# A change to a kernel

A Trainium2 kernel in Tile. Each change is traced through the code before it is run; then its result is given, and at the end why.

## The inputs

From the reference program:

~~~python
D_MODEL = 2048
BATCH = 1
SEQ = 256
DEPTH = 1
MIX_WIDTH = D_MODEL
POOL_WIDTH = MIX_WIDTH // 2
RWKV_WIDTH = MIX_WIDTH - POOL_WIDTH
POOL_WINDOWS = (2, 4, 8, 16)
N_POOL_GROUPS = len(POOL_WINDOWS)
POOL_GROUP = POOL_WIDTH // N_POOL_GROUPS
HEAD_SIZE = 64
N_RWKV_HEADS = RWKV_WIDTH // HEAD_SIZE
D_DECAY_LORA = 64
D_AAA_LORA = 64
D_MV_LORA = 32
D_GATE_LORA = 160
D_FF = 4 * D_MODEL
D_PLE = 256
NORM_EPS = 1e-6
GN_EPS = 64e-5
SHIFT_WIDTH = 3 * RWKV_WIDTH + D_DECAY_LORA + D_AAA_LORA + D_GATE_LORA
IN_WIDTH = POOL_WIDTH + SHIFT_WIDTH
GLA_HEADS = 4
GLA_DK = D_MODEL // 16
GLA_DV = D_MODEL // 8
GLA_GATE_RANK = 16
GLA_GATE_TAU = 16.0
GLA_CHUNK = 64
CONV_WIDTH = 4
NSA_HEADS = 8
NSA_KV_HEADS = 2
NSA_GROUP = NSA_HEADS // NSA_KV_HEADS
NSA_HEAD_DIM = 128
CMP_BLOCK = 32
CMP_STRIDE = 16
CMP_HIDDEN = 128
SEL_BLOCK = 64
SEL_TOPK = 16
WINDOW = 512
Q_BLOCK = 128
D_FF_2 = -(-8 * D_MODEL // (3 * 256)) * 256
EPS = 1e-6
NEG = -1e30
GLA_QK = GLA_HEADS * GLA_DK
def setup_inputs(seed=0):
    out = dict(first_inputs(seed))
    for name, value in second_inputs(seed + 1).items():
        if name != "x":
            out[name + "_2"] = value
    return out
def setup_inputs(seed=0):
    import zlib
    import numpy as np
    out = dict(_drawn_inputs(seed))
    spreads = {}
    factors = {'attn_norm': 3.089,
     'k_k': 6.054,
     'gn_g': 6.863,
     'gn_b': 6.575,
     'mlp_norm': 2.685,
     'ple_norm': 174.383,
     'attn_norm_g_2': 4.241,
     'gla_gate_w2_2': 3.24,
     'gla_gate_b_2': 64.0,
     'gla_norm_g_2': 6.719,
     'nsa_q_norm_g_2': 8.0,
     'nsa_kc_norm_g_2': 200.0,
     'nsa_ks_norm_g_2': 26.646,
     'nsa_kw_norm_g_2': 23.585,
     'cmp_k_pos_2': 8.0,
     'cmp_v_pos_2': 22.983,
     'ffn_norm_g_2': 12.669}
    for name, (base, spread) in spreads.items():
        noise = np.random.default_rng([zlib.crc32(name.encode()), seed]).standard_normal(out[name].shape)
        drawn = base * np.exp(spread * noise) if base else spread * noise
        out[name] = __import__('jax').numpy.asarray(drawn.astype(out[name].dtype))
    for name, factor in factors.items():
        out[name] = (out[name] * factor).astype(out[name].dtype)
    return out
~~~

## The kernel

This version passes the check below. Parts that the changes do not touch are left out, as marked.

~~~python
import math
from contextlib import ExitStack
from functools import partial
import numpy as np
import concourse.bass as bass
import concourse.tile as tile
from concourse import mybir
F32 = mybir.dt.float32
F32R = mybir.dt.float32r
I32 = mybir.dt.int32
U8 = mybir.dt.uint8
AF = mybir.ActivationFunctionType
ALU = mybir.AluOpType
AX = mybir.AxisListType
PSUM = bass.MemoryType.PSUM
DRAM = bass.MemoryType.DRAM
T = 256
D = 2048
EPS = 1e-6
GN_EPS = 64e-5
KAPPA = math.exp(-0.5)
NEG = -1e30
def _constants():
# ... lines 24 to 26 left out
    same = (i[:, None] // 64 == i[None, :] // 64).astype(f)
    s, t = i[:, None] % 64, i[None, :] % 64
    scores = np.where(i[None, :] < 64, s < t, s <= t).astype(f)
    reset = np.tile((np.arange(T) % 64 != 0).astype(f), (128, 1))
# ... lines 31 to 36 left out
    return {
        "ident": ident, "same": same, "center": ident - same / 64, "scores": scores, "rows32": rows, "reset": reset,
        "inv": np.tile(inv, (128, 1)), "causal": causal, "cmp_ok": cmp_ok,
        "halves": (0.5 * ((i[:, None] % 32 == np.arange(30)) & (i[:, None] < 64))).astype(f), "ones": np.ones((128, 1), f),
    }
CONST = _constants()
LEVELS = (1, 2, 4, 8, 16, 32, 64)
def _masks():
    i = np.arange(128)
    s, t = i[:, None], i[None, :]
    out = []
    for m in LEVELS:
        out.append((s // (2 * m) == t // (2 * m)) & (s // m % 2 == 0) & (t // m % 2 == 1))
    return np.concatenate([x.astype(np.float32) for x in out], axis=1)
GLA_MASKS = _masks()
COLS = {}
_PARAMS = [
# ... lines 54 to 62 left out
NCOL = _off
COFF = {}
# ... lines 65 to 68 left out
NCONST = _off
def lay_a(w, nt):
    k, n = w.shape
    full = np.zeros((k, nt * 128), np.float32) if nt * 128 != n else w
    if nt * 128 != n:
        full[:, :n] = w
    return np.ascontiguousarray(full.reshape(k // 1024, 8, 128, nt, 128).transpose(3, 0, 2, 1, 4))
def lay_b(w):
    k, n = w.shape
    return np.ascontiguousarray(w.reshape(k // 256, 2, 128, n // 512, 512).transpose(3, 0, 2, 1, 4))
def col(v):
    v = np.asarray(v).reshape(-1)
    return v.reshape(-1, 128).T
def arrays_of(inputs):
    f = np.float32
    g = {k: np.asarray(v) for k, v in inputs.items()}
    x = g["x"][0]
    w = g["w_in"][0]
    zpad = np.zeros((D, 96), f)
    o = 1024
    parts = [w[:, o + 3072:o + 3200], w[:, o + 3200:o + 3328], np.concatenate([w[:, o + 3328:o + 3360], zpad], 1)]
# ... lines 90 to 93 left out
    a = {}
    a["xT"] = np.ascontiguousarray(x.T.reshape(4, 4, 128, T).transpose(0, 2, 1, 3))
    a["x"] = np.ascontiguousarray(x)
    a["w_in"] = lay_a(np.concatenate(parts, 1), 35)
    lora = np.zeros((8, 128, 384), f)
    lora[:, :64, :128] = g["w_up"][0].reshape(64, 8, 128).transpose(1, 0, 2)
    lora[:, 64:, :128] = g["a_up"][0].reshape(64, 8, 128).transpose(1, 0, 2)
    lora[:, :, 128:256] = g["g_up"][0][:128].reshape(128, 8, 128).transpose(1, 0, 2)
    lora[:, :32, 256:384] = g["g_up"][0][128:].reshape(32, 8, 128).transpose(1, 0, 2)
    a["lora"] = lora
    a["pool_w"] = np.ascontiguousarray(g["pool_w"][0].reshape(4, 2, 128, 256).transpose(0, 2, 1, 3))
    a["w_out"] = lay_b(g["w_out"][0])
    a["w_ffn_up"] = lay_b(g["w_ffn_up"][0])
    a["w_ffn_down"] = lay_b(g["w_ffn_down"][0])
    a["w_ple_gate"] = lay_b(g["w_ple_gate"][0])
    a["w_ple_proj"] = lay_b(g["w_ple_proj"][0])
    a["pT"] = np.ascontiguousarray(g["p"][0, 0].T.reshape(2, 128, T).transpose(1, 0, 2))
    a["final_norm"] = np.ascontiguousarray(g["final_norm"].reshape(1, D))
    v = g["w_in_2"][0]
    z16 = np.zeros((D, 16), f)
    z72 = np.zeros((D, 72), f)
    special = np.concatenate([v[:, 2048:2064], z16, v[:, 5648:5672], z72], 1)
    a["w_in_2a"] = lay_a(np.concatenate([special, v[:, 4112:4624], v[:, :2048]], 1), 21)
# ... lines 117 to 119 left out
    for n in ("k", "v"):
        a[f"cmp_{n}_w1"] = np.ascontiguousarray(g[f"cmp_{n}_w1_2"][0].reshape(4, 8, 128, 128).transpose(0, 2, 1, 3))
        a[f"cmp_{n}_w2"] = np.ascontiguousarray(g[f"cmp_{n}_w2_2"][0])
    a["w_out_2"] = lay_b(g["w_out_2"][0])
# ... lines 124 to 142 left out
def row(ap):
    return bass.AP(tensor=ap.tensor, offset=ap.offset, ap=[[0, 128], [1, ap.shape[-1]]])
class Kern:
    def __init__(self, tc, es, I):
        self.tc, self.nc, self.I, self.es = tc, tc.nc, I, es
        P = self.pool
# ... lines 149 to 155 left out
        self.fr = P("fr", 2, PSUM)
# ... lines 157 to 160 left out
    def pool(self, name, bufs, space=None, es=None):
        kw = {"space": space} if space is not None else {}
        return (es or self.es).enter_context(self.tc.tile_pool(name=name, bufs=bufs, **kw))
    def c(self, name):
        o, n = COFF[name]
        return self.cst[:, o:o + n]
    def p(self, name, j=0, n=1):
        o, _ = COLS[name]
        return self.cols[:, o + j:o + j + n]
    def rsqrt(self, pool, out, x, p0=0):
        nc = self.nc
        shape = [p0 + x.shape[0]] + list(x.shape[1:])
        t = pool.tile(shape, I32, name="rq_t", tag="rq_t" + str(shape), bufs=1)[p0:]
        b = pool.tile(shape, F32, name="rq_b", tag="rq_b" + str(shape), bufs=1)[p0:]
        y = out
        nc.vector.tensor_scalar(t, x.bitcast(I32), 1, None, op0=ALU.logical_shift_right)
        nc.vector.tensor_scalar(y.bitcast(I32), t, -1.0, float(0x5f3759df), op0=ALU.mult, op1=ALU.add)
        for _ in range(3):
            nc.vector.tensor_mul(b, y, y)
            nc.vector.scalar_tensor_tensor(b, b, -0.5, x, ALU.mult, ALU.mult)
            nc.vector.scalar_tensor_tensor(y, b, 1.5, y, ALU.add, ALU.mult)
    def head_rsqrt_sums(self, psum, pool, sq, same, guard):
        tag = "fr" if psum is self.fr else "ch"
        ps = psum.tile([128, 512], F32, name=tag, tag=tag)
        for t in range(2):
            self.mm(ps[:, 2 * t:2 * t + 2], sq[:, t * 128:(t + 1) * 128], same[:, ::64])
        r = pool.tile([128, 2, 2], F32, name="hr", tag="hr")
        m = pool.tile([128, 2, 2], F32, name="hm", tag="hm")
        guard(m, ps[:, :4].rearrange("p (t h) -> p t h", t=2))
        self.rsqrt(pool, r, m)
        return r
    def head_rsqrt_rows(self, psum, pool, r):
        nc = self.nc
        x = pool.tile([128, 2, 2, 64], F32, name="hx", tag="hx")
        nc.vector.tensor_copy(x, r.unsqueeze(3).to_broadcast([128, 2, 2, 64]))
        tag = "fr" if psum is self.fr else "ch"
        ps = psum.tile([128, 512], F32, name=tag, tag=tag)
        for t in range(2):
            nc.tensor.transpose(ps[:, t * 128:t * 128 + 128], x[:, t].rearrange("p h c -> p (h c)"), self.c("ident"))
        return ps[:, :T]
    def load(self, src, n=1024):
        r = self.raw.tile([128, 1024], F32, name="r", tag="r")[:, :n]
        self.nc.sync.dma_start(r, src)
        return r
    def stream(self, src):
        nc = self.nc
        r = self.pre.pop(0) if self.pre else self.load(src)
        h = self.hi.tile([128, 1024], F32R, name="h", tag="h")
        nc.scalar.copy(h, r)
        l = self.lo.tile([128, 1024], F32R, name="l", tag="l")
        self.turn += 1
        eng = nc.gpsimd if self.share and self.turn % self.share == 0 else nc.vector
        eng.tensor_sub(l, r, h.bitcast(F32))
        return h, l
    def split(self, hi, lo, src):
        self.nc.scalar.copy(hi, src)
        self.nc.vector.tensor_sub(lo, src, hi.bitcast(F32))
    def gemm_a(self, w, i, act, o=None):
        nc = self.nc
        if o is None:
            o = self.acc.tile([128, 512], F32, name="acc", tag="acc")[:, :T]
# ... lines 222 to 233 left out
    def act_pair(self):
        return [self.big.tile([128, 16, T], F32R, name="x" + p, tag="x" + p) for p in "hl"]
    def act_tiles(self):
        return [[x[:, k] for k in range(16)] for x in self.act_pair()]
    def quart_tile(self, part, dtype=F32):
        return self.quart.tile([128, 4, T], dtype, name="q" + part, tag="q" + part)
    def half_tiles(self, parts=2):
        out = [], []
        for _ in range(parts):
            for side, part in zip(out, "hl"):
                q = self.quart_tile(part, F32R)
                side += [q[:, k] for k in range(4)]
        return out
    def rstd_cols(self, pool, ss, n, eps):
        m = pool.tile(list(ss.shape), F32, name="ms", tag="ms", bufs=2)
        self.nc.vector.tensor_scalar(m, ss, 1.0 / n, eps, ALU.mult, ALU.add)
        r = pool.tile(list(ss.shape), F32, name="rs", tag="rs", bufs=2)
        self.rsqrt(pool, r, m)
        return r
    def rstd_rows(self, pool, r, ps=None):
        nc = self.nc
        ps = self.fr.tile([128, 512], F32, name="fr", tag="fr")
        for t in range(2):
            nc.tensor.transpose(ps[:, t * 128:(t + 1) * 128], r[:, t:t + 1].to_broadcast([128, 128]), self.c("ident"))
        rb = pool.tile([128, T], F32, name="rb", tag="rb")
        nc.vector.tensor_copy(rb, ps[:, :T])
        return rb
    def block1_in(self):
        nc, I = self.nc, self.I
        xh, xl = self.act_tiles()
        self.pre = []
        self.cols = self.const.tile([128, NCOL], F32, name="cols")
        self.cst = self.const.tile([128, NCONST], F32, name="cst")
        nc.scalar.dma_start(self.cols, I["cols"])
        raws = []
        zero = self.fp.tile([128, 512], F32, name="zero", tag="BKh")
        nc.vector.memset(zero, 0.0)
        warm = self.ch.tile([128, 512], F32, name="ch", tag="ch")
        for _ in range(7):
# ... lines 273 to 285 left out
    def block1_stats(self):
# ... lines 287 to 289 left out
        for q, r in enumerate(self.raws):
            sq = self.quart_tile("l")
            nc.scalar.activation(sq, r, AF.Square)
            part = self.fp.tile([128, T], F32, name="part", tag=("kk", "sq", "k2", "rkk")[q])
# ... lines 294 to 298 left out
        ps = self.fr.tile([128, 512], F32, name="fr", tag="fr")
# ... lines 300 to 303 left out
    def shifted(self, pool, ps, mu, tag, out=None, bufs=2):
        nc = self.nc
        z = pool.tile([128, T + 1], F32, name="z", tag="z_" + tag, bufs=bufs)
        F = self.fp
        nc.gpsimd.memset(z[:, 0:1], 0.0)
        nc.vector.tensor_mul(z[:, 1:], ps, self.rb)
        d = F.tile([128, T], F32, name="d", tag="zd")
        nc.gpsimd.tensor_sub(d, z[:, :T], z[:, 1:])
        if out is None:
            out = z[:, 1:]
        nc.vector.scalar_tensor_tensor(out, d, mu, z[:, 1:], ALU.mult, ALU.add)
        return out
    def mm(self, out, lhsT, rhs, start=True, stop=True):
        self.nc.tensor.matmul(out, lhsT, rhs, start=start, stop=stop)
    def first_tiles(self, w, n, act):
        nc = self.nc
        out = [self.acc.tile([128, 512], F32, name="acc", tag="acc")[:, :T] for _ in range(n)]
# ... lines 321 to 331 left out
    def rwkv_lora(self, act):
        nc, w = self.nc, self.I["w_in"]
        L = self.lp
        first = self.first_tiles(w, 3, act)
        self.block1_stats()
        wa = self.shifted(L, first[0], self.p("mu_wa"), "wa", bufs=1)
        nc.scalar.activation(wa[:64], wa[:64], AF.Tanh)
        sg = []
        for q in range(2):
            z = self.shifted(L, first[1 + q], self.p("mu_g", q), f"g{q}", bufs=1)
            nc.scalar.activation(z, z, AF.Tanh, scale=0.5)
            nc.vector.tensor_scalar(z, z, 0.5, 0.5, ALU.mult, ALU.add)
            sg.append(z)
        self.wa, self.sg = wa, sg
        h = self.const.tile([128, 24], F32, name="negs")
        nc.vector.tensor_scalar_mul(h[:, 0:8], self.p("w0", 0, 8), 0.5)
# ... lines 348 to 350 left out
    def rwkv_front(self, j, act):
        nc, w = self.nc, self.I["w_in"]
        F, S = self.fp, self.store
        lora = F.tile([128, 128], F32, name="lora", tag="lora", bufs=2)
        nc.scalar.dma_start(lora, self.I["lora"][j, :, :128])
        def tmp(tag, shape=(128, T), bufs=1, pool=F):
            return pool.tile(list(shape), F32, name=tag, tag=tag, bufs=bufs)
        if j in (3, 4):
            x = self.quart_tile("h").rearrange("p k t -> p (k t)")
            AR = x[:, :512].rearrange("p (c x t) -> p c x t", c=4, x=2)
            BKt = x[:, 512:].rearrange("p (c t) -> p c t", c=4)
            G = self.quart_tile("l").rearrange("p k t -> p (k t)").rearrange("p (h c t) -> p h c t", h=2, c=4)
        else:
            AR = S.tile([128, 4, 2, 64], F32, name="AR", tag="AR", bufs=4)
            G = S.tile([128, 2, 4, 128], F32, name="G", tag="G", bufs=4)
            BKt = S.tile([128, 4, 128], F32, name="BKt", tag="BKt", bufs=4)
# ... lines 367 to 369 left out
        else:
            UV = S.tile([128, 4, 128], F32, name="UV", tag="UV", bufs=5)
            bv = tmp("bv", bufs=5, pool=S)
        pc = S.tile([128, 4], F32, name="pc", tag="pc", bufs=6)
        rk = self.acc.tile([128, 512], F32, name="acc", tag="acc")
# ... lines 375 to 383 left out
        nc.scalar.activation(sq, zk, AF.Square, scale=self.p("k_k", j))
        hr = self.head_rsqrt_sums(self.fr, F, sq, self.c("same"), lambda o, i: nc.vector.tensor_scalar_max(o, i, 1e-24))
        sig = []
        for q, bias in ((0, self.h_w0), (1, self.h_a0)):
            ps = self.fr.tile([128, 512], F32, name="fr", tag="fr")
            self.mm(ps[:, :T], lora[q * 64:(q + 1) * 64, :128], self.wa[q * 64:(q + 1) * 64])
            x = tmp(f"sig{q}")
            nc.scalar.activation(x, ps[:, :T], AF.Tanh, bias=bias[:, j:j + 1], scale=0.5)
            nc.scalar.activation(x, x, AF.Copy, bias=0.5, scale=0.5)
            sig.append(x)
        yield
# ... lines 395 to 398 left out
        nc.scalar.activation(e_in, cum, AF.Exp, scale=-KAPPA)
        nc.gpsimd.tensor_sub(sg, cum, sg)
        e_ex = sg
        nc.scalar.activation(e_ex, sg, AF.Exp, scale=-KAPPA)
# ... lines 403 to 407 left out
        nc.scalar.activation(e_end, e_end, AF.Exp, scale=KAPPA)
        e_inv = cum
        nc.scalar.activation(e_inv, cum, AF.Exp, scale=KAPPA)
        kk = tmp("kk")
        inv = self.head_rsqrt_rows(self.fr, F, hr)
        nc.vector.scalar_tensor_tensor(kk, zk, self.p("k_k", j), inv, ALU.mult, ALU.mult)
        v4 = lambda x: x.rearrange("p (c t) -> p c t", c=4)
        nc.vector.scalar_tensor_tensor(AR[:, :, 0], v4(kk), -1.0, v4(e_ex), ALU.mult, ALU.mult)
        k2 = tmp("k2")
        nc.scalar.activation(k2, a, AF.Identity, scale=self.p("k_a", j), bias=self.omka[:, j:j + 1])
        nc.vector.tensor_mul(k2, k2, zk)
        b = a
        nc.vector.tensor_mul(b, kk, a)
        nc.vector.tensor_mul(AR[:, :, 1], v4(zr), v4(e_in))
        BKh = tmp("BKh", (128, 512)).rearrange("p (c x s) -> p c x s", c=4, x=2)
        nc.gpsimd.tensor_mul(BKh[:, :, 0], v4(b), v4(e_inv))
        nc.gpsimd.tensor_mul(BKh[:, :, 1], v4(k2), v4(e_inv))
        BKe = tmp("BKe", (128, 512)).rearrange("p (c x s) -> p c x s", c=4, x=2)
        nc.gpsimd.tensor_mul(BKe[:, :, 0], v4(b), v4(e_end))
# ... lines 427 to 429 left out
        ps = self.fr.tile([128, 512], F32, name="fr", tag="fr")
        self.mm(ps[:, :T], self.c("same"), rkk)
        nc.vector.tensor_mul(bv, ps[:, :T], v)
        yield
        m = self.c("scores").unsqueeze(1).to_broadcast([128, 4, 128])
        for h in range(2):
            ps = self.fr.tile([128, 512], F32, name="fr", tag="fr")
            for c in range(4):
                sl = slice(h * 64, h * 64 + 64)
                self.mm(ps[:, c * 128:(c + 1) * 128], BKh[sl, c].rearrange("p x s -> p (x s)"),
                        AR[sl, c].rearrange("p x s -> p (x s)"))
            nc.scalar.copy(G[:, h], ps.rearrange("p (c t) -> p c t", c=4))
            nc.gpsimd.tensor_mul(G[:, h], G[:, h], m)
        ps = self.fr.tile([128, 512], F32, name="fr", tag="fr")
        for c in range(4):
            nc.tensor.transpose(ps[:, c * 128:(c + 1) * 128], BKe[:, c].rearrange("p x s -> p (x s)"), self.c("ident"))
        nc.scalar.copy(BKt, ps.rearrange("p (c t) -> p c t", c=4))
        ps = self.fr.tile([128, 512], F32, name="fr", tag="fr")
        for c in range(4):
            self.mm(ps[:, c * 128:(c + 1) * 128], vp[:, c * 64:c * 64 + 128], self.c("center"))
        nc.scalar.copy(UV[64:], ps[64:].rearrange("p (c t) -> p c t", c=4))
        yield dict(AR=AR, G=G, BKt=BKt, UV=UV, bv=bv, pc=pc, j=j)
    def rwkv_inverse(self, tiles):
        nc = self.nc
        R = self.ip
        nb = len(tiles) * 16
        nd = self.dram.tile([nb, 32, 32], F32, name="nd", tag="nd")
        q_ = nc.sync
        for i, d in enumerate(tiles):
            for q in range(2):
                b0 = i * 16 + q * 8
                sl = slice(32 * q, 32 * q + 32)
                q_.dma_start(nd[b0:b0 + 8].rearrange("b s t -> s b t"),
                             d["G"][sl, :, :, 32 * q:32 * q + 32].rearrange("s h c t -> s (h c) t"))
        N = R.tile([4 * nb, 32, 32], F32, name="N", tag="N")
        for g in range(4):
            q_.dma_start(N[g * nb:(g + 1) * nb], nd)
        X = R.tile([4 * nb, 8, 32], F32, name="X", tag="X")
        eng = nc.vector
        eng.tensor_copy(X, self.c("rows32").rearrange("b (i t) -> b i t", i=8))
        for s in range(31):
            w, r = 31 - s, s // 4 + 1
            t = R.tile([4 * nb, 128], F32, name="xt", tag="xt", bufs=2)
# ... lines 473 to 476 left out
        xd = self.dram.tile([nb, 8, 4, 32], F32, name="xd", tag="xd")
# ... lines 478 to 480 left out
        for i, d in enumerate(tiles):
            G = d["G"]
# ... lines 483 to 487 left out
            x11 = R.tile([32, 2, 4, 32], F32, name="x11", tag="x11")
            nc.vector.transpose(x11.rearrange("s h c t -> s (h c) t"), G[0:32, :, :, 0:32].rearrange("s h c t -> s (h c) t"))
            pe = self.ch.tile([128, 512], F32, name="ch", tag="ch")
            E = R.tile([64, 2, 4, 32], F32, name="E", tag="E")
# ... lines 492 to 504 left out
    def after(self, ins, first):
        self.tc.add_manual_dep(ins.ins, first.ins.name, mybir.DependencyInfo(
            mybir.DependencyClass.NoSync, mybir.DependencyReason.DATA), reason="bank")
    def rwkv_chain(self, tiles):
        nc = self.nc
        C = self.cp
        for d in tiles:
            d["S"] = C.tile([128, 128], F32, name="S", tag="S", bufs=2)
            nc.gpsimd.memset(d["S"], 0.0)
            d["Y"] = C.tile([128, 4, 2, 64], F32, name="Y", tag="Y", bufs=2)
        heads = [slice(0, 64), slice(64, 128)]
        for c in range(4):
            for d in tiles:
                AR, G, UV, BKt, S = d["AR"], d["G"], d["UV"], d["BKt"], d["S"]
                ps = self.ch.tile([128, 512], F32, name="ch", tag="ch")
                rhs = C.tile([64, 128], F32, name="rhs", tag="rhs", bufs=2)
# ... lines 521 to 525 left out
                for h, hs in enumerate(heads):
                    self.mm(ps[:64, 128 + h * 64:192 + h * 64], G[0:64, h, c, 0:64], rhs[:, hs])
                nc.scalar.copy(UV[:64, c], ps[:64, 128:256])
                for h, hs in enumerate(heads):
                    last = nc.tensor.matmul(ps[64:128, hs], G[:, h, c, 64:128], UV[:, c, hs], start=c == 0,
                                            stop=c == 0 or h == 1)
                if c < 3:
                    m = nc.tensor.matmul(ps[:, 384:512], BKt[:, c], UV[:, c], start=True, stop=True)
                    self.after(m, last)
                    for h, hs in enumerate(heads):
                        nc.vector.scalar_tensor_tensor(S[hs, hs], S[hs, hs], d["pc"][hs, c:c + 1],
                                                       ps[hs, 384 + h * 64:448 + h * 64], ALU.mult, ALU.add)
                nc.scalar.copy(d["Y"][64:, c], ps[64:, :128].rearrange("p (h i) -> p h i", h=2))
    def rwkv_post(self, tiles, mix, bank=None):
        nc = self.nc
        C = self.cp
        ss = C.tile([128, 16], F32, name="pss", tag="pss")
        loras = []
        for i, d in enumerate(tiles):
            lora = C.tile([128, 256], F32, name="lorag", tag="lorag", bufs=2)
            nc.scalar.dma_start(lora, self.I["lora"][d["j"], :, 128:])
            loras.append(lora)
            Y8 = d["Y"][64:].rearrange("p c h i -> p (c h) i")
            sq = C.tile([128, 8, 64], F32, name="psq", tag="psq")
# ... lines 550 to 552 left out
        r = C.tile([128, 16], F32, name="psr", tag="psr")
        self.rsqrt(C, r[64:], ss[64:], 64)
        for i, d in enumerate(tiles):
            j, Y, lora = d["j"], d["Y"], loras[i]
            Y8 = Y[64:].rearrange("p c h i -> p (c h) i")
            nc.vector.tensor_mul(Y8, Y8, r[64:, 8 * i:8 * i + 8].unsqueeze(2).to_broadcast([64, 8, 64]))
            ps = bank if bank is not None else self.fr.tile([128, 512], F32, name="fr", tag="fr")
            self.mm(ps[:, T:], lora[:, :128], self.sg[0], True, False)
            self.mm(ps[:, T:], lora[:, 128:], self.sg[1], False, True)
            for c in range(4):
                nc.tensor.transpose(ps[:, c * 64:c * 64 + 64], Y[64:, c].rearrange("p h i -> p (h i)"),
                                    self.c("ident")[64:, 64:])
            y = C.tile([128, T], F32, name="y", tag="y")
            nc.scalar.activation(y, ps[:, :T], AF.Identity, scale=self.p("gn_g", j), bias=self.p("gn_b", j))
            nc.gpsimd.tensor_add(y, y, d["bv"])
            nc.vector.tensor_mul(y, y, ps[:, T:])
            self.split(mix[0][j], mix[1][j], y)
    def pool_path(self, act, mix, side):
        nc = self.nc
        U = self.fp
        pending = None
        for g in range(4):
            if g % 2 == 0:
                w = self.raw.tile([128, 1024], F32, name="r", tag="r").rearrange("p (g n) -> p g n", g=2)
                nc.sync.dma_start(w, self.I["pool_w"][g:g + 2].rearrange("g p k n -> p g (k n)"))
            ds = []
            ps2 = self.acc.tile([128, 512], F32, name="acc", tag="acc")
            for q in range(2):
                self.gemm_a(self.I["w_in"], 27 + 2 * g + q, act, ps2[:, q * T:q * T + T])
            for q in range(2):
                ps = ps2[:, q * T:q * T + T]
                u = U.tile([128, 64 + T], F32, name="u", tag="vp", bufs=2)[:, :16 + T]
# ... lines 585 to 587 left out
                for step in range(g + 1):
                    b = U.tile([128, 512], F32, name="us", tag="BKh" if step % 2 else "BKe")[:, :16 + T]
# ... lines 590 to 592 left out
                d = U.tile([128, T], F32, name="pd", tag=("sig0", "sig1", "cum", "e_in")[g % 2 * 2 + q])
                nc.vector.scalar_tensor_tensor(d, a[:, 16:], 1.0 / m, u[:, 16:], ALU.mult, ALU.subtract)
                f = U.tile([128, 16], F32, name="pf", tag="pf")
# ... lines 596 to 604 left out
    def pool_out(self, g, w, ds, mix):
        nc = self.nc
        bank = self.acc.tile([128, 512], F32, name="acc", tag="acc")
        for o in range(2):
            ps = bank[:, o * T:o * T + T]
            for k in range(2):
                c0 = k * 256 + o * 128
                self.mm(ps, w[:, g % 2, c0:c0 + 128], ds[k], k == 0, k == 1)
            j = 2 * g + o
            y = self.fp.tile([128, T], F32, name="py", tag="kk")
            nc.vector.tensor_scalar_mul(y, ps[:, :T], self.p("pool_scale", j))
            self.split(mix[0][j], mix[1][j], y)
    def block1_mix(self):
# ... lines 618 to 629 left out
        tiles = []
        bank = self.acc.tile([128, 512], F32, name="acc", tag="acc")
# ... lines 632 to 644 left out
        for side, more in zip(mixr, self.half_tiles(1)):
# ... lines 646 to 653 left out
    def ple_proj(self):
        nc, F = self.nc, self.fp
        p0 = self.load(self.I["pT"].rearrange("p k t -> p (k t)"), 512)
        act = []
        for k, tags in enumerate((("e_end", "k2"), ("rkk", "sq"))):
            h, l = (F.tile([128, T], F32R, name="p" + t, tag=t) for t in tags)
            self.split(h, l, p0[:, k * T:k * T + T])
            act.append((h, l))
        self.proj_dram = self.dram.tile([2, 128, D], F32, name="pj", tag="pj")
        for n in range(4):
            ps = self.acc2()
            self.gemm_b_part(ps, self.I["w_ple_proj"], n, act, 0, True, True)
            stage = self.raw.tile([128, 1024], F32, name="r", tag="r")
            for t in range(2):
                y = stage[:, t * 512:t * 512 + 512]
                nc.scalar.activation(y, ps[t], AF.Copy, scale=0.5)
                nc.scalar.dma_start(self.proj_dram[t, :, n * 512:n * 512 + 512], y)
    def gemm_b_part(self, ps, w, n, act, k0, first, last, side=None):
        nc = self.nc
        nk = len(act)
# ... lines 674 to 690 left out
    def acc2(self):
        return [self.acc.tile([128, 512], F32, name="acc", tag="acc") for _ in range(2)]
# ... lines 693 to 695 left out
        ps = {}
# ... lines 697 to 707 left out
    def begin_norm(self, gain, halves=False):
        self.n_gain = self.p(gain, 0, 16) if isinstance(gain, str) else gain
        parts = [self.half_tiles(), self.half_tiles()] if halves else [self.act_tiles()]
        self.n_act = [x for part in parts for x in zip(*part)]
        self.n_ss = self.small.tile([128, 2, 4], F32, name="nss", tag="nss", bufs=2)
    def norm_chunk(self, n):
        self.square_chunk(self.n_ss, n)
        if n < 3:
            self.late = partial(self.norm_turn, n)
        else:
            self.norm_turn(n)
    def norm_turn(self, n, anchor=None):
        nc = self.nc
        banks = [self.fr.tile([128, 512], F32, name="fr", tag="fr") for _ in range(2)]
# ... lines 722 to 739 left out
    def square_chunk(self, ss, n):
        sl = slice(n * 512, n * 512 + 512)
        for t in range(2):
            j = self.junk.tile([128, 512], F32, name="junk", tag="junk")
            self.nc.scalar.activation(j, self.x[:, t, sl], AF.Square, accum_out=ss[:, t, n:n + 1])
    def end_norm(self, ss=None):
        s = self.small.tile([128, 2], F32, name="nsum", tag="nsum", bufs=2)
        self.nc.vector.reduce_sum(s, self.n_ss if ss is None else ss, AX.X)
        return s
    def load_x(self):
        self.x = self.res.tile([128, 2, D], F32, name="x_res")
        for t in range(2):
            self.nc.scalar.dma_start(self.x[:, t], self.I["x"][t * 128:(t + 1) * 128])
    def add_x(self, n, ps, scale=None):
        nc = self.nc
        for t in range(2):
            xs = self.x[:, t, n * 512:n * 512 + 512]
            if scale is None:
                nc.vector.tensor_add(xs, xs, ps[t])
            else:
                nc.vector.scalar_tensor_tensor(xs, ps[t], scale[:, t:t + 1], xs, ALU.mult, ALU.add)
    def block1(self):
        nc, I = self.nc, self.I
# ... lines 763 to 774 left out
        r2 = self.small.tile([128, 2], F32, name="r2", tag="r2")
# ... lines 776 to 780 left out
        def down(s, add):
            for n in range(4):
                ps = self.acc2()
                self.gemm_b_part(ps, I["w_ffn_down"], n, hidden[s], s * 8, True, True)
                add(n, ps)
        def last(n, ps):
            self.add_x(n, ps, r2)
            self.norm_chunk(n)
        for s in range(8):
            hidden[s] = list(zip(*self.half_tiles()))
            for i in range(2):
# ... lines 792 to 794 left out
                for t in range(2):
                    a = tp.tile([128, 512], F32, name="relu", tag="relu")
                    nc.scalar.activation(a, ps[t], AF.Relu)
                    c.append(tp.tile([128, 512], F32, name="relu2", tag=f"relu2{t}"))
# ... lines 799 to 806 left out
    def to_hidden(self, cols, chunks, anchor):
        nc = self.nc
        banks = [self.fr.tile([128, 512], F32, name="fr", tag="fr") for _ in range(2)]
        for k in range(4):
            for t in range(2):
                o = k % 2 * 256 + t * 128
                m = nc.tensor.transpose(banks[k // 2][:, o:o + 128], cols[t][:, k * 128:k * 128 + 128], self.c("ident"))
                self.after(m, anchor)
        for k in range(4):
            self.split(*chunks[k], banks[k // 2][:, k % 2 * 256:k % 2 * 256 + 256])
    def finish_out1(self, n, ps):
        self.add_x(n, ps)
        self.norm_chunk(n)
    def ple(self):
        nc, I = self.nc, self.I
# ... lines 822 to 824 left out
        rh = self.small.tile([128, 2], F32, name="rh", tag="r2")
        nc.vector.tensor_scalar_mul(rh, r, 0.5)
        act = self.n_act
        gg = self.small.tile([128, 16], F32, name="gg", tag="gg")
        nc.vector.tensor_mul(gg, self.p("final_norm", 0, 16), self.p("attn_norm_g_2", 0, 16))
        fn = tp.tile([128, D], F32, name="fn")
        nc.scalar.dma_start(fn, row(I["final_norm"]))
        proj = tp.tile([128, 2, D], F32, name="proj")
# ... lines 833 to 835 left out
        ss4 = self.small.tile([128, 2, 4], F32, name="ss4", tag="ss4b")
        def gains(n, anchor=None):
            sl = slice(n * 512, n * 512 + 512)
            self.norm_turn(n, anchor)
            for t in range(2):
                g = tp.tile([128, 512], F32, name="gate", tag="gate", bufs=2)
                nc.vector.tensor_mul(self.x[:, t, sl], self.x[:, t, sl], fn[:, sl])
                nc.scalar.activation(g, self.x[:, t, sl], AF.Square, accum_out=ss4[:, t, n:n + 1])
        for n in range(4):
# ... lines 845 to 847 left out
            for t in range(2):
                g = tp.tile([128, 512], F32, name="gate", tag="gate", bufs=2)
# ... lines 850 to 856 left out
        m34 = self.small.tile([128, 4], F32, name="m34", tag="m34")
# ... lines 858 to 861 left out
        r = self.small.tile([128, 4], F32, name="r34", tag="r34")
# ... lines 863 to 867 left out
        self.x_dram = self.dram.tile([2, 128, D], F32, name="xd2", tag="xd2")
# ... lines 869 to 872 left out
    def block2(self, out):
        nc, I = self.nc, self.I
        act = self.n_act
        W = I["w_in_2a"]
# ... lines 877 to 879 left out
        self.np = self.pool("nsa", 1, es=nes)
        mix = self.act_pair()
        mixg, mixn = ([[m[:, k + j] for j in range(8)] for m in mix] for k in (0, 8))
        def scaled(ps, pool, tag, bufs=1):
            z = pool.tile([128, T], F32, name=tag, tag=tag, bufs=bufs)
            nc.vector.tensor_mul(z, ps, self.rb2)
            return z
        Q = self.sh.tile([128, 4, T], F32, name="Q")
        Kt = self.sh.tile([128, 4, T], F32, name="Kt")
        Vg = self.sh.tile([128, 2, 8, 128], F32, name="Vg")
        hconv = self.sh.tile([128, 64], F32, name="hconv")
# ... lines 891 to 894 left out
        Xs = self.np.tile([128, 2048], F32, name="X", tag="P1")
        Xs = [Xs[:, i * 960:i * 960 + 960].rearrange("p (j h n) -> p j h n", j=32, h=2) for i in range(2)]
        for i, n in enumerate("kv"):
            z = self.np.tile([128, 2, T], F32, name="cz", tag="Ssb", bufs=2)
# ... lines 899 to 903 left out
        KT, V = self.nsa_kv(act, self.compress_hidden([self.compress_split(x) for x in Xs], hidden))
        kcT, vc = [self.compress(n, x) for n, x in zip("kv", hidden)]
        for h in range(2):
            QT = self.nsa_q(act, h)
# ... lines 908 to 918 left out
        rh = self.small.tile([128, 2], F32, name="rh34", tag="rh34")
        nc.vector.tensor_scalar_mul(rh, self.r34, 0.5)
        for n in range(2):
            ps = self.acc2()
            self.gemm_b_part(ps, I["w_in_2b"], 4 + n, act, 0, True, True)
            so = self.gp.tile([128, 4, T], F32, name="so", tag=("b", "so")[n]).rearrange("p (t a) c -> p t (a c)", t=2)
# ... lines 925 to 934 left out
        self.x = self.res.tile([128, 2, D], F32, name="x_res2")
# ... lines 936 to 943 left out
    def finish_out2(self, n, ps):
        self.add_x(n, ps)
        self.norm_chunk(n)
    def nsa_gates(self, sp):
        nc = self.nc
        g = self.sh.tile([64, T], F32, name="gsig")
        nc.scalar.activation(g[32:64], sp[32:64], AF.Tanh, scale=0.5)
        nc.vector.tensor_scalar(g[32:64], g[32:64], 0.5, 0.5, ALU.mult, ALU.add)
        ps = self.fr.tile([128, 512], F32, name="fr", tag="fr")
        for t in range(2):
            nc.tensor.transpose(ps[:, t * 32:t * 32 + 32], g[32:64, t * 128:t * 128 + 128], self.c("ident")[32:64, 32:64])
        gates = self.sh.tile([128, 2, 32], F32, name="gates")
        nc.vector.tensor_copy(gates, ps[:, :64].rearrange("p (t g) -> p t g", t=2))
        return gates
    def compress_in(self, n, z, X):
        nc = self.nc
        pos = self.p(n + "_pos", 0, 32)
        for h in range(2):
            zv = z[:, h].rearrange("p (b i) -> p i b", i=16)
            for q in range(2):
                nc.vector.tensor_add(X[:, q * 16:q * 16 + 16, h], zv[:, :, q:q + 15],
                                     pos[:, q * 16:q * 16 + 16].unsqueeze(2).to_broadcast([128, 16, 15]))
    def compress_split(self, X):
        nc = self.nc
        out = []
        for q in range(2):
            XX = self.gp.tile([128, 4, T], F32R, name="XX", tag="b" if out else "E", bufs=1 if out else 2)
            XX = XX.rearrange("p k t -> p (k t)").rearrange("p (j a n) -> p j a n", a=2, n=32)
            nc.gpsimd.memset(XX[:, :, :, 30:].bitcast(F32), 0.0)
            x = X[:, q * 16:q * 16 + 16].rearrange("p j h n -> p j (h n)")
            nc.scalar.copy(XX[:, :, 0, :30], x)
            nc.vector.tensor_sub(XX[:, :, 1, :30], x, XX[:, :, 0, :30].bitcast(F32))
            out.append(XX)
        return out
    def compress_hidden(self, Xs, hidden):
        nc = self.nc
        for n, X in zip("kv", Xs):
            ps = self.ch.tile([128, 512], F32, name="ch", tag="ch")
            hidden.append(ps)
            for c in range(4):
                r = self.load(self.I[f"cmp_{n}_w1"][c].rearrange("p j n -> p (j n)"))
                for q, (pool, tag) in enumerate(((self.hi, "h"), (self.lo, "l"))):
                    w = pool.tile([128, 1024], F32R, name=tag, tag=tag)
# ... lines 987 to 995 left out
    def compress(self, n, ps):
        nc, N = self.nc, self.np
        parts = self.raw.tile([128, 1024], F32, name="r", tag="r")[:64, :256].rearrange("p (a n) -> p a n", a=2)
        nc.scalar.copy(parts, ps[:64, :256].rearrange("p (a n) -> p a n", a=2))
        ps = self.ch.tile([128, 512], F32, name="ch", tag="ch")
        for a in range(2):
            self.mm(ps[:, :30], parts[:, a], self.c("halves")[:64], a == 0, a == 1)
        th = N.tile([128, 30], F32, name="cth", tag="cth2")
        nc.scalar.activation(th, ps[:, :30], AF.Tanh)
        hid = N.tile([128, 30], F32, name="chid", tag="chid")
        nc.vector.scalar_tensor_tensor(hid, th, 1.0, ps[:, :30], ALU.add, ALU.mult)
        w2 = N.tile([128, 128], F32, name="w2", tag="w2")
        nc.scalar.dma_start(w2, self.I[f"cmp_{n}_w2"])
        ps = self.ch.tile([128, 512], F32, name="ch", tag="ch")
        o = N.tile([15, 2, 128], F32, name="c" + n)
# ... lines 1011 to 1015 left out
        ss = N.tile([15, 2], F32, name="css")
        j = N.tile([15, 128], F32, name="cj")
# ... lines 1018 to 1020 left out
        sr = N.tile([15, 2], F32, name="csr")
        self.rsqrt(N, sr, ss)
        nc.vector.tensor_mul(o, o, sr.unsqueeze(2).to_broadcast([15, 2, 128]))
        ps = self.ch.tile([128, 512], F32, name="ch", tag="ch")
        kT = N.tile([128, 2, 15], F32, name="kcT")
# ... lines 1026 to 1029 left out
    def normed_heads(self, ps, t):
        nc, N = self.nc, self.np
        kx = N.tile([128, 4, 128], F32, name="kx", tag="kx", bufs=1)
        nc.scalar.activation(kx, ps.rearrange("p (h d) -> p h d", h=4), AF.Copy, scale=self.r34[:, t:t + 1])
        sq = N.tile([128, 512], F32, name="kxs", tag="Ssb", bufs=2).rearrange("p (h d) -> p h d", h=4)
        nc.scalar.activation(sq, kx, AF.Square)
        ss = N.tile([128, 4], F32, name="kss", tag="kss", bufs=2)
        nc.vector.reduce_sum(ss, sq, AX.X)
        nc.vector.tensor_scalar(ss, ss, 1.0 / 128, EPS, ALU.mult, ALU.add)
        sr = N.tile([128, 4], F32, name="ksr", tag="ksr", bufs=2)
        self.rsqrt(N, sr, ss)
        nc.vector.tensor_mul(kx, kx, sr.unsqueeze(2).to_broadcast([128, 4, 128]))
        p = self.fr.tile([128, 512], F32, name="fr", tag="fr")
# ... lines 1043 to 1045 left out
    def nsa_kv(self, act, side):
        nc, N = self.nc, self.np
        KT = N.tile([128, 2, 2, T], F32, name="KT")
        V = N.tile([128, 2, 4, 128], F32, name="V")
        ps = self.acc2()
# ... lines 1051 to 1055 left out
        ps = self.acc2()
# ... lines 1057 to 1060 left out
    def nsa_q(self, act, kv):
        nc = self.nc
        QT = self.np.tile([128, 4, T], F32, name="QT", tag="QT", bufs=2)
        ps = self.acc2()
        self.gemm_b_part(ps, self.I["w_in_2b"], 2 + kv, act, 0, True, True)
        for t in range(2):
            p = self.normed_heads(ps[t], t)
            nc.scalar.activation(QT[:, :, t * 128:t * 128 + 128], p, AF.Copy, scale=self.p("q_g"))
        return QT
    def nsa_attend(self, kv, QT, KT, V, kcT, vc, gates, mix):
        nc, N = self.nc, self.np
        scale = 128 ** -0.5
        gk = gates[:, :, kv * 12:kv * 12 + 12].rearrange("p t (h i) -> p t h i", i=3)
        ps = self.ch.tile([128, 512], F32, name="ch", tag="ch")
# ... lines 1075 to 1078 left out
        sc = N.tile([128, 2, 4, 15], F32, name="csc", tag="csc")
        ok = self.c("cmp_ok").rearrange("p (t n) -> p t n", t=2).unsqueeze(2).to_broadcast([128, 2, 4, 15])
        cmp_neg = N.tile([128, 30], F32, name="cneg", tag="cneg")
# ... lines 1082 to 1086 left out
        mx = N.tile([128, 8], F32, name="cmx", tag="cmx")
# ... lines 1088 to 1090 left out
        nc.scalar.activation(s8, s8, AF.Exp, scale=scale)
# ... lines 1092 to 1100 left out
        PC = []
        for t in range(2):
            PC.append(N.tile([15, 4, 128], F32, name="PC", tag="PC", bufs=2))
            ps = self.ch.tile([128, 512], F32, name="ch", tag="ch")
# ... lines 1105 to 1108 left out
        def scores(t, h):
            w = t * 128 + 128
            ps = self.ch.tile([128, 512], F32, name="ch", tag="ch")
            so = ps[:, :2 * w].rearrange("p (a s) -> p a s", a=2)
            self.mm(so, QT[:, h, t * 128:t * 128 + 128], KT[:, kv, :, :w])
            S = N.tile([128, 2, T], F32, name="S", tag="Ssb", bufs=2)[:, :, :w]
            nc.vector.tensor_add(S, so, causal[:, 256 - w:].unsqueeze(1).to_broadcast([128, 2, w]))
            m = N.tile([128, 2], F32, name="m", tag="mx", bufs=2)
            nc.vector.reduce_max(m, S, AX.X)
            nc.vector.tensor_scalar_mul(m, m, -scale)
            sm = N.tile([128, 2], F32, name="sm", tag="sm", bufs=2)
# ... lines 1120 to 1128 left out
        S = scores(*todo[0])
        for i, (t, h) in enumerate(todo):
            nextS = scores(*todo[i + 1]) if i < 7 else None
            if h == 0:
                P = N.tile([128, 2048], F32, name="P", tag="P1")[:, :(t + 1) * 1024].rearrange(
                    "p (a s h t) -> p a s h t", a=2, h=4, t=128)
            if t == 1 or h % 2 == 0:
                pst = self.ch.tile([128, 512], F32, name="ch", tag="ch")
# ... lines 1137 to 1145 left out
            S = nextS
            if h < 3:
                continue
            ps = self.ch.tile([128, 512], F32, name="ch", tag="ch")
# ... lines 1150 to 1159 left out
    def conv(self, i, ps, w, Q, Kt):
        nc, H = self.nc, self.sh
        u = H.tile([128, T + 3], F32, name="cu", tag="cu", bufs=2)
        nc.gpsimd.memset(u[:, :3], 0.0)
        nc.vector.tensor_mul(u[:, 3:], ps, self.rb2)
        c = H.tile([128, T], F32, name="cc", tag="cc", bufs=3)
        nc.gpsimd.tensor_scalar_mul(c, u[:, :T], w[:, i:i + 1])
        for q in range(1, 4):
            m = H.tile([128, T], F32, name="cm", tag="cm", bufs=2)
            nc.scalar.mul(m, u[:, q:q + T], w[:, q * 16 + i:q * 16 + i + 1])
            nc.gpsimd.tensor_add(c, c, m)
        th = H.tile([128, T], F32, name="cth", tag="cth", bufs=2)
# ... lines 1172 to 1175 left out
    def v_rows(self, i, c, Vg):
        nc = self.nc
        p = self.acc.tile([128, 512], F32, name="acc", tag="acc")
        for t in range(2):
            nc.tensor.transpose(p[:, t * 128:t * 128 + 128], c[:, t * 128:t * 128 + 128], self.c("ident"))
        nc.scalar.copy(Vg[:, :, i - 8], p[:, :256].rearrange("p (t e) -> p t e", t=2))
    def gla_scores(self, sp, Q, K):
        nc, G = self.nc, self.gp
        gw = self.raw.tile([128, 1024], F32, name="r", tag="r")[:16, :512]
        nc.sync.dma_start(gw, self.I["gate_w2"])
        mraw = self.raw.tile([128, 1024], F32, name="r", tag="r")[:, :896]
        nc.sync.dma_start(mraw, self.I["gla_masks"])
        masks = G.tile([128, 7, 128], U8, name="masks")
        nc.scalar.copy(masks, mraw.rearrange("p (m t) -> p m t", m=7))
        b = G.tile([128, 4, T], F32, name="b", tag="b")
        e = G.tile([128, 4, T], F32, name="e", tag="E", bufs=2)
        mn = G.tile([128, 4, T], F32, name="mn", tag="E", bufs=2)
        for h in range(4):
            if h % 2 == 0:
                ps = self.fr.tile([128, 512], F32, name="fr", tag="fr")
# ... lines 1196 to 1200 left out
        nc.scalar.activation(e, e, AF.Exp, scale=-1.0)
        nc.scalar.activation(e, e, AF.Ln, bias=1.0)
# ... lines 1203 to 1205 left out
        scA = G.tile([128, 4, T], F32, name="scA")
        scB = G.tile([128, 4, 128], F32, name="scB")
        sc = [scA[:, :, :128], scB]
        ps = [self.fr.tile([128, 512], F32, name="fr", tag="fr") for _ in range(2)]
# ... lines 1210 to 1216 left out
        def flat(x):
            return x.rearrange("p h t -> p (h t)")
        for li, m in enumerate(LEVELS):
            E = G.tile([128, 4, T], F32, name="E", tag="E", bufs=2)
# ... lines 1221 to 1232 left out
            for t in range(2):
                ps = self.fr.tile([128, 512], F32, name="fr", tag="fr")
# ... lines 1235 to 1239 left out
        E = G.tile([128, 4, T], F32, name="E", tag="E", bufs=2)
        end = G.tile([128, 4], F32, name="end")
# ... lines 1242 to 1246 left out
        nc.scalar.activation(E, E, AF.Exp, scale=tau)
        nc.vector.tensor_mul(E[:, :, :128], E[:, :, :128], K[:, :, :128])
        nc.vector.tensor_mul(E[:, :, 128:], E[:, :, 128:], Q[:, :, 128:])
        ps = self.fr.tile([128, 512], F32, name="fr", tag="fr")
# ... lines 1251 to 1254 left out
    def gla_out(self, sc, Vg):
        nc, G = self.nc, self.gp
        scA, scB = sc
        rs = G.tile([128, 2, 4], F32, name="grs")
        o = [G.tile([128, 4, 256], F32, name="go", tag="E", bufs=2) for _ in range(2)]
        for t in range(2):
            for hp in range(2):
                ps = self.fr.tile([128, 512], F32, name="fr", tag="fr")
                last = None
                for q in range(2):
# ... lines 1265 to 1274 left out
                    j = self.sh.tile([128, 256], F32, name="gj", tag="cth", bufs=2)
# ... lines 1276 to 1278 left out
        gr = G.tile([128, 2, 4], F32, name="grr")
        self.rsqrt(G, gr.rearrange("p t h -> p (t h)"), rs8)
        return o, gr
    def gla_gate(self, h, o, gr, so, mix):
        nc, G = self.nc, self.gp
        if h == 0:
            self.hng = G.tile([128, 2], F32, name="hng")
# ... lines 1286 to 1288 left out
        ps = self.fr.tile([128, 512], F32, name="fr", tag="fr")
# ... lines 1290 to 1299 left out
    def ffn2(self, r, out):
        nc, I = self.nc, self.I
# ... lines 1302 to 1304 left out
        tiles = self.act_tiles()
        def store(n, ps):
            self.add_x(n, ps)
            for t in range(2):
                sl = slice(n * 512, n * 512 + 512)
                nc.sync.dma_start(out[t * 128:t * 128 + 128, sl], self.x[:, t, sl])
        def down(s, add):
            for n in range(4):
                ps = self.acc2()
                self.gemm_b_part(ps, I["w_down_2"], n, hidden(s), s * 8, True, True)
                add(n, ps)
        def hidden(s):
            return list(zip(*(x[s % 2 * 8:s % 2 * 8 + (8 if s < 5 else 4)] for x in tiles)))
        for g in range(11):
# ... lines 1319 to 1321 left out
            for t in range(2):
                gate.append(tp.tile([128, 512], F32, name="gate", tag=f"gate{t}"))
# ... lines 1324 to 1334 left out
def body(tc, I, out):
    es = ExitStack()
    k = Kern(tc, es, I)
    k.block1()
    k.block2(out)
    es.close()
def kernel(**inputs):
    import concourse.bacc as bacc
    from concourse.bass_utils import run_bass_kernel_spmd
    arrays = arrays_of(inputs)
    nc = bacc.Bacc("TRN2", target_bir_lowering=False, num_devices=1)
    I = {n: nc.dram_tensor(n, a.shape, mybir.dt.from_np(a.dtype), kind="ExternalInput").ap() for n, a in arrays.items()}
    out = nc.dram_tensor("out", (T, D), F32, kind="ExternalOutput").ap()
    with tile.TileContext(nc, schedule_with_timeline_sim=True) as tc:
        body(tc, I, out)
    r = run_bass_kernel_spmd(nc, [arrays], core_ids=[0])
    return r.results[0]["out"].reshape(1, T, D)
~~~

## The check

Each version is built for the chip and then run in the instruction-level simulator with its race detector on. The run must end, and the outputs must be finite and agree with the reference within bounds. A version can fail by a data race, a semaphore race, a deadlock, NaN or inf, wrong values, a read of memory that it has not written, or a refusal by the build. The simulator fills memory that was never written with NaN and refuses most reads of bytes that still belong to an earlier tile. Tile gives a tile its slot at its first write; tiles of one tag take their slots in the order in which the code first writes them, while other ready work may be reordered; a deadlock over slots is found when the kernel is built. The race detector takes semaphore waits and drains, with what follows from them, as order. Queue order serves between TensorE's matmuls and transposes, except in the row-tile case below; on another engine it does not order a compute instruction's write after an earlier compute instruction's read, whatever the distance. It also counts as data races, when nothing orders them, two engines on one PSUM bank and 32-partition quadrant, reads included; two matmuls from different row tiles of one tiling mode into one bank and quadrant; and two Pool instructions in which different Q7 cores both read or both write the same 16 partitions, the cores being counted from each operand's start partition. A wait on an engine's compute instruction covers its earlier compute instructions. Most reads of SBUF or PSUM bytes last written under another tensor's name are refused, padding included.

## Change 1, to the kernel above

~~~diff
--- before.py
+++ after.py
@@ -384,11 +384,17 @@
         nc.scalar.activation(sq, zk, AF.Square, scale=self.p("k_k", j))
         hr = self.head_rsqrt_sums(self.fr, F, sq, self.c("same"), lambda o, i: nc.vector.tensor_scalar_max(o, i, 1e-24))
         sig = []
+        ps = self.fr.tile([128, 512], F32, name="fr", tag="fr")
+        last = None
+        for q in range(2):
+            m = nc.tensor.matmul(ps[:, q * T:q * T + T], lora[q * 64:(q + 1) * 64, :128],
+                                 self.wa[q * 64:(q + 1) * 64], start=True, stop=True)
+            if last is not None:
+                self.after(m, last)
+            last = m
         for q, bias in ((0, self.h_w0), (1, self.h_a0)):
-            ps = self.fr.tile([128, 512], F32, name="fr", tag="fr")
-            self.mm(ps[:, :T], lora[q * 64:(q + 1) * 64, :128], self.wa[q * 64:(q + 1) * 64])
             x = tmp(f"sig{q}")
-            nc.scalar.activation(x, ps[:, :T], AF.Tanh, bias=bias[:, j:j + 1], scale=0.5)
+            nc.scalar.activation(x, ps[:, q * T:q * T + T], AF.Tanh, bias=bias[:, j:j + 1], scale=0.5)
             nc.scalar.activation(x, x, AF.Copy, bias=0.5, scale=0.5)
             sig.append(x)
         yield
@@ -432,13 +438,18 @@
         nc.vector.tensor_mul(bv, ps[:, :T], v)
         yield
         m = self.c("scores").unsqueeze(1).to_broadcast([128, 4, 128])
+        banks = [self.fr.tile([128, 512], F32, name="fr", tag="fr") for _ in range(2)]
+        last = None
+        for c in range(4):
+            for h in range(2):
+                sl = slice(h * 64, h * 64 + 64)
+                one = nc.tensor.matmul(banks[h][:, c * 128:(c + 1) * 128], BKh[sl, c].rearrange("p x s -> p (x s)"),
+                                       AR[sl, c].rearrange("p x s -> p (x s)"), start=True, stop=True)
+                if last is not None:
+                    self.after(one, last)
+                last = one
         for h in range(2):
-            ps = self.fr.tile([128, 512], F32, name="fr", tag="fr")
-            for c in range(4):
-                sl = slice(h * 64, h * 64 + 64)
-                self.mm(ps[:, c * 128:(c + 1) * 128], BKh[sl, c].rearrange("p x s -> p (x s)"),
-                        AR[sl, c].rearrange("p x s -> p (x s)"))
-            nc.scalar.copy(G[:, h], ps.rearrange("p (c t) -> p c t", c=4))
+            nc.scalar.copy(G[:, h], banks[h].rearrange("p (c t) -> p c t", c=4))
             nc.gpsimd.tensor_mul(G[:, h], G[:, h], m)
         ps = self.fr.tile([128, 512], F32, name="fr", tag="fr")
         for c in range(4):
~~~

### Trace

1. The diff, hunk by hunk.
- Hunk 1, `rwkv_front`, gate section. The two lora matmuls (q = 0, 1) move out of the activation loop into a loop of their own. Both write one `fr` PSUM tile `ps` of [128, 512] fp32, at columns `q*T : q*T+T`. Before, each had its own `fr` tile. A `self.after(m, last)` edge links the second to the first. The Tanh reads `ps[:, q*T:q*T+T]`. Operands are `lora[q*64:(q+1)*64, :128]` and `self.wa[q*64:(q+1)*64]`.
- Hunk 2, scores section. Two `fr` tiles `banks[0]` and `banks[1]` are named up front. The eight matmuls run with c outer and h inner, chained by `self.after`. The copies to `G[:, h]` and the mask multiplies follow in a separate loop.

2. Hunk 1, shapes and build legality. T = 256.
- q = 0 writes `ps[:, 0:256]`, bytes 0 to 1023 of each partition. q = 1 writes `ps[:, 256:512]`, bytes 1024 to 2047.
- A [128, 512] fp32 tile is 2048 bytes per partition, which is exactly one bank, so both outputs lie in the same bank.
- lhsT is [64, 128], so K = 64 and M = 128. The rhs is `self.wa` sliced to [64, 256]. Each output is 128 partitions by 256 columns, under the 512-column limit.
- lhsT and rhs start on the same partition in each trip, 0 and then 64.
- `self.after` takes `ins.ins` and `first.ins.name`. The objects passed are return values of `nc.tensor.matmul`, which carry `.ins` as in the `self.after(m, last)` call in `rwkv_chain`.
No operand here is illegal for TensorE or PSUM.

3. Hunk 1, written bits. Does the second `start=True` spoil the first result? The Trainium skill, "PSUM — Partial Sum Buffer", states that a first matmul clears the written bits over the whole bank and the quadrants it writes, but not the data. Trip q = 1 clears the bits for columns 0 to 255 as well, and their values stay readable. Both matmuls carry `start=True, stop=True`, so nothing accumulates onto columns 0 to 255 afterwards. The Tanh for q = 0 reads the bytes that trip 0 wrote, and the Tanh for q = 1 reads those of trip 1. The values are the same as before if the writes land cleanly.

4. Hunk 1, row tiles. Which part of the array does each matmul use? The Trainium skill, "TensorE: Matmul & The Clock Gate", states that the row of the tile position follows the partition where lhsT and rhs start in SBUF, and that matmuls on distinct row groups run concurrently, a few nanoseconds apart.
- Trip q = 0: operands on partitions 0 to 63, row position 0, K = 64, M = 128.
- Trip q = 1: operands on partitions 64 to 127, row position 64, K = 64, M = 128.
The tile size is the same in both trips, so these are two different row tiles of one tiling mode. Both outputs cover partitions 0 to 127, which is all four quadrants, in the one bank found in step 2. The columns are disjoint. The PSUM page cited in step 3 says that different row tiles cannot access one bank at the same time and that software must synchronise them. It also reports the collision as measured for two such writes into one bank and quadrant.

5. Hunk 1, what orders the two writes? There are three candidates.
- Queue order on TensorE. The check accepts it between TensorE instructions except across row tiles, and this pair is across row tiles. Matmuls start and finish in program order, but the second streams into the bank while the first is still streaming.
- `self.after(m, last)`. Its body builds `mybir.DependencyClass.NoSync`. That edge fixes the issue order at scheduling time and emits no semaphore wait or drain.
- A wait through another engine. Trip 1 needs `lora` from the DMA on the scalar queue, `self.wa` from `rwkv_lora`, and the slot of `ps`. All three were already required by trip 0, and none depends on trip 0 having finished. Tile gives two TensorE instructions on one tile queue order only.
In the passing code the two row tiles wrote two separate `fr` tiles. With `P("fr", 2, PSUM)` these were either two banks, or one slot reused after the Tanh had read it, which passes through a ScalarE wait. The change removes that separation. At j = 0, the first call of `rwkv_front`, two matmuls from row tiles 0 and 64 write one bank and all four quadrants with no wait between them. The same holds for every later j. This is a PSUM bank conflict of the kind the check counts as a data race.

6. Hunk 1, readers. The two Tanh activations read the bank from ScalarE. Can the q = 0 read overlap the q = 1 matmul? Both matmuls come before both reads in the code, and Tile serialises same-bank pairs of two engines within one tile, so the first Tanh waits for the second matmul. The `sig0` and `sig1` tiles are written by the Tanh before the Copy reads them, as before. No second fault arises here.

7. Hunk 1, slots. The section now takes one `fr` slot instead of two. The preceding `fr` tile in `head_rsqrt_sums` is released after `guard` reads `ps[:, :4]`, a VectorE instruction that needs nothing from the new tile. No cycle can form from this tile.

8. Hunk 2, banks and row tiles.
- c = 0, h = 0: partitions 0 to 63, `banks[0][:, 0:128]`.
- c = 0, h = 1: partitions 64 to 127, `banks[1][:, 0:128]`.
- c = 2, h = 0: `banks[0][:, 256:384]`.
- c = 3, h = 1: `banks[1][:, 384:512]`.
Each bank receives one row tile only: `banks[0]` row 0 and `banks[1]` row 64. Two live tiles do not share a bank, so the neighbours that overlap in the array write different banks. Within a bank the four writes come from one row tile, where queue order serves. Every matmul has `start=True`, none accumulates, and all 512 columns are written before `nc.scalar.copy(G[:, h], banks[h]...)`. The interleaving is sound.

9. Hunk 2, slots. Two `fr` tiles are live at once in a pool of two. `banks[0]` gets its slot at c = 0, h = 0 and `banks[1]` at c = 0, h = 1. The copy that frees `banks[0]` now stands behind the chain, so both slots must come free first. The previous `fr` tile is read by `nc.vector.tensor_mul(bv, ps[:, :T], v)` before the `yield`, and the `inv` tile by the `kk` instruction, neither of which needs the score matmuls. What runs at the `yield` is in `block1_mix`, whose deciding lines are left out. On the printed lines no `fr` tile is held across that point, so no slot deadlock follows.

10. Weighing. Hunk 2 closes on the one-row-tile-per-bank layout, with only the unseen driver as a small chance of a slot cycle at build time. Hunk 1 puts row tiles 0 and 64 of one tiling mode into one bank and all its quadrants, linked only by a NoSync edge. That holds on every schedule and is met at the first `rwkv_front` call, before hunk 2 runs. The forecast is a data race, reported as a PSUM bank conflict between the two lora matmuls.

Verdict before the run: it fails with a data race (chance of passing: 6 in 100).

### Result

The version failed with a data race.

~~~text
PsumBankConflict: PSUM bank conflict (core 0): PE WRITE(fr_645) and the earlier PE WRITE(fr_645) both use PSUM bank 5, partitions 0-31, and nothing orders them: the earlier instruction is PE instruction #318 and engine PE is only synchronized with PE instructions through #298. PSUM collision: two Tensor Engine matmuls from different row tiles (stationary operands at SBUF partitions 0 and 64, tiling mode 64x128) write the same PSUM bank quadrant (partitions 0-127 and 0-127) without ordering. The PE array runs different row tiles of one tiling mode concurrently; on trn2 this is NRT error 1004 (PSUM_COLLISION) at 4 or more fp32 columns per matmul and silently wrong sums at 1-2 columns.
Prior Instruction I-646 :  PE Matmult wait:S[DMAHW3_49]>=16 out=[dt.float32@fr_645_set:[[512, 128], [1, 256]]] in=[dt.float32@z_386_set+1:[[257, 64], [1, 256]], dt.float32@lora_414_set:[[128, 64], [1, 128]]] start_tensor_calc=True stop_tensor_calc=True tile_size=(64, 128) tile_position=(0, 0) 
Current Instruction I-647 :  PE Matmult out=[dt.float32@fr_645_set+256:[[512, 128], [1, 256]]] in=[dt.float32@z_386_set+16449:[[257, 64], [1, 256]], dt.float32@lora_414_set+8192:[[128, 64], [1, 128]]] start_tensor_calc=True stop_tensor_calc=True tile_size=(64, 128) tile_position=(64, 0)  update:S[PE_49]+=2
~~~

## Trying a fix

Steps 4 and 5 found this fault: I-646 and I-647 are the two lora matmuls, tile positions (0, 0) and (64, 0) in mode 64x128, both writing `fr_645` in PSUM bank 5. Each row tile needs its own `fr` tile, as hunk 2 already does.

~~~diff
--- before.py
+++ after.py
@@ -385,8 +385,8 @@
         hr = self.head_rsqrt_sums(self.fr, F, sq, self.c("same"), lambda o, i: nc.vector.tensor_scalar_max(o, i, 1e-24))
         sig = []
-        ps = self.fr.tile([128, 512], F32, name="fr", tag="fr")
+        banks = [self.fr.tile([128, 512], F32, name="fr", tag="fr") for _ in range(2)]
         last = None
         for q in range(2):
-            m = nc.tensor.matmul(ps[:, q * T:q * T + T], lora[q * 64:(q + 1) * 64, :128],
+            m = nc.tensor.matmul(banks[q][:, :T], lora[q * 64:(q + 1) * 64, :128],
                                  self.wa[q * 64:(q + 1) * 64], start=True, stop=True)
             if last is not None:
@@ -395,5 +395,5 @@
         for q, bias in ((0, self.h_w0), (1, self.h_a0)):
             x = tmp(f"sig{q}")
-            nc.scalar.activation(x, ps[:, q * T:q * T + T], AF.Tanh, bias=bias[:, j:j + 1], scale=0.5)
+            nc.scalar.activation(x, banks[q][:, :T], AF.Tanh, bias=bias[:, j:j + 1], scale=0.5)
             nc.scalar.activation(x, x, AF.Copy, bias=0.5, scale=0.5)
             sig.append(x)
~~~

Two live `fr` tiles hold separate banks, so the adjacent lora matmuls no longer meet in one. Both `fr` slots must be free together, and the earlier tile is released by `guard`, which waits for neither matmul. The pair stays chained and each Tanh reads 256 written columns. What remains is a slot cycle in the left-out driver or a fault in hunk 2 that the first one hid; both look unlikely. Chance of passing: 91 in 100.

The patched version passed the check.

The run confirms the cure: row positions 0 and 64 now write separate `fr` tiles and keep their `NoSync` edge (not run on a chip). The patch gives up hunk 1's shared bank and single slot and adds no wait between the pair. The forecast's "Both `fr` slots must be free together" is false: each tile takes its slot at its own first write. Its slot-cycle doubt rested on left-out lines. Hunk 2 was not tested alone.

## Why change 1 failed

The rule comes from the Trainium skill, "PSUM — Partial Sum Buffer": different row tiles may not write one bank at once without synchronisation, disjoint columns or not. Before the change, each q had its own `fr` tile, which kept the two row tiles apart.

A chip would be harmed too: with 256 columns per matmul, the message and the page give error 1004 (not run on a chip).

The trace in hindsight. Steps 4 and 5 decided it: row positions 0 and 64, one bank, and only a `NoSync` edge between the two writes.

Step 9 rested on the left-out lines of `block1_mix`. That doubt is settled for hunk 2: the failing version was built and reached the simulator, and the patched version keeps both `banks` tiles of the scores section. The interleaving of step 8 also stands there. Step 6, on two reads of one shared lora tile, was not put to the test by the pass, since the patched version gives each Tanh its own tile. Step 5's remark that j = 0 is the first call also rests on left-out lines; the fault does not depend on it. The trace named no second fault, and none appeared.

To carry over. When a change moves matmuls from separate PSUM tiles into one tile, compare the start partitions of their SBUF operands. Different row tiles of one tiling mode writing one bank and quadrant are not ordered by queue order or by a `NoSync` edge, even on disjoint columns.
